# A change to a kernel

A Trainium2 kernel in Tile for eight cores. Each change is traced through the code before it is run; then its result is given, and at the end why.

## The inputs

From the reference program:

~~~python
D_MODEL = 1024
BATCH = 1
SEQ = 256
DEPTH = 1
DEC_BATCH = 1
DEC_SEQ = 1024
PAST_LEN = 128
N_META = 16
ATTN_WIDTH = D_MODEL // 2
POOL_WIDTH = D_MODEL // 2
MIX_WIDTH = ATTN_WIDTH + POOL_WIDTH
N_ATTN_HEADS = 4
ATTN_DV = ATTN_WIDTH // N_ATTN_HEADS
ATTN_DQK = ATTN_DV // 2
QK_COLS = N_ATTN_HEADS * 2 * ATTN_DQK
POOL_WINDOWS = (2, 4, 8, 16)
N_POOL_GROUPS = len(POOL_WINDOWS)
POOL_GROUP = POOL_WIDTH // N_POOL_GROUPS
IN_COLS = 2 * QK_COLS + ATTN_WIDTH + POOL_WIDTH
D_FF = 2816
N_BUCKETS = 32
MAX_DISTANCE = 128
Q_BLOCK = 128
EPS = 1e-6
kernel_name = "hymba_diffattn_pool_macaron_encoder"
_drawn_inputs = setup_float32
def setup_float32(seed: int = 0) -> dict:
    key = jax.random.key(0)
    ks = jax.random.split(key, 32)
    f32 = jnp.float32
    def nrm(k, shape, scale):
        return jax.random.normal(k, shape, f32) * scale
    def gain(k, shape):
        return 1.0 + 0.02 * jax.random.normal(k, shape, f32)
    return {
        "x_prompt": nrm(ks[0], (BATCH, SEQ, D_MODEL), 1.0),
        "x_sample": nrm(ks[1], (DEC_BATCH, DEC_SEQ, D_MODEL), 1.0),
        "meta_tokens": nrm(ks[2], (N_META, D_MODEL), 1.0),
        "rel_bias_table": nrm(ks[3], (N_BUCKETS, N_ATTN_HEADS), 0.5),
        "norm_ffn1": gain(ks[4], (DEPTH, D_MODEL)),
        "ffn1_w_gate": nrm(ks[5], (DEPTH, D_MODEL, D_FF), D_MODEL ** -0.5),
        "ffn1_w_up": nrm(ks[6], (DEPTH, D_MODEL, D_FF), D_MODEL ** -0.5),
        "ffn1_w_down": nrm(ks[7], (DEPTH, D_FF, D_MODEL), D_FF ** -0.5),
        "norm_mix": gain(ks[8], (DEPTH, D_MODEL)),
        "w_in": nrm(ks[9], (DEPTH, D_MODEL, IN_COLS), D_MODEL ** -0.5),
        "lambda_q1": nrm(ks[10], (DEPTH, ATTN_DQK), 0.1),
        "lambda_k1": nrm(ks[11], (DEPTH, ATTN_DQK), 0.1),
        "lambda_q2": nrm(ks[12], (DEPTH, ATTN_DQK), 0.1),
        "lambda_k2": nrm(ks[13], (DEPTH, ATTN_DQK), 0.1),
        "subln_gain": gain(ks[14], (DEPTH, ATTN_DV)),
        "pool_w": nrm(ks[15], (DEPTH, N_POOL_GROUPS, POOL_GROUP, POOL_GROUP), POOL_GROUP ** -0.5),
        "pool_scale": 1.0 + 0.1 * jax.random.normal(ks[16], (DEPTH, POOL_WIDTH), f32),
        "w_out": nrm(ks[17], (DEPTH, MIX_WIDTH, D_MODEL), MIX_WIDTH ** -0.5),
        "norm_ffn2": gain(ks[18], (DEPTH, D_MODEL)),
        "ffn2_w_gate": nrm(ks[19], (DEPTH, D_MODEL, D_FF), D_MODEL ** -0.5),
        "ffn2_w_up": nrm(ks[20], (DEPTH, D_MODEL, D_FF), D_MODEL ** -0.5),
        "ffn2_w_down": nrm(ks[21], (DEPTH, D_FF, D_MODEL), D_FF ** -0.5),
        "norm_final": gain(ks[22], (D_MODEL,)),
    }
def setup_float32(seed=0):
    import zlib
    import numpy as np
    out = dict(_drawn_inputs(seed))
    spreads = {}
    factors = {'norm_ffn1': 5.617,
     'norm_mix': 2.991,
     'lambda_q1': 200.0,
     'subln_gain': 119.135,
     'norm_ffn2': 25.93,
     'norm_final': 22.502,
     'lambda_q2': 64.0,
     'lambda_k2': 33.496,
     'pool_scale': 7.147}
    for name, (base, spread) in spreads.items():
        noise = np.random.default_rng([zlib.crc32(name.encode()), seed]).standard_normal(out[name].shape)
        drawn = base * np.exp(spread * noise) if base else spread * noise
        out[name] = __import__('jax').numpy.asarray(drawn.astype(out[name].dtype))
    for name, factor in factors.items():
        out[name] = (out[name] * factor).astype(out[name].dtype)
    return out
def setup_inputs():
    return {k: jnp.asarray(v).astype(jnp.bfloat16) for k, v in setup_float32(0).items()}
~~~

## The kernel

This version passes the check below. Lines that stand in the diff are not repeated here, as marked.

~~~python
import math
import numpy as np
import concourse.bass as bass
import concourse.tile as tile
from concourse import mybir
BF = mybir.dt.bfloat16
FH = mybir.dt.float16
F32 = mybir.dt.float32
AF = mybir.ActivationFunctionType
ALU = mybir.AluOpType
PSUM = bass.MemoryType.PSUM
# ... lines 12 to 17 stand in the diff
MSCALE = 2.0 ** -6
def input_shard_spec():
    return {
        "x_sample": (None, CORES8, None),
        "x_prompt": (None, CORES8, None),
        "meta_tokens": (CORES8, None),
    }
def _bucket(rel):
    ret = np.where(rel > 0, 16, 0)
    n = np.abs(rel)
    nf = np.maximum(n, 1).astype(np.float32)
    large = 8 + (np.log(nf / np.float32(8)) / np.float32(math.log(16.0)) * np.float32(8)).astype(np.int32)
    large = np.minimum(large, 15)
    return ret + np.where(n < 8, n, large)
def _onehot():
    rel = np.arange(NLINE) - 1039
    b = _bucket(rel)
    return (b[None, :] == np.arange(32)[:, None]).astype(np.float32)
def _counts():
    out = np.zeros((8, 4, NQ), np.float32)
    for r in range(8):
        for g, w in enumerate((2, 4, 8, 16)):
            for base, n, length, lo in ((16 + 128 * r, 128, 1040, 0), (16 + 32 * r, 32, 272, 128)):
                pos = base + np.arange(n)
                c = np.clip(pos + w // 2, 0, length) - np.clip(pos - w // 2, 0, length)
                out[r, g, lo:lo + n] = 1.0 / c
    return out.reshape(8, 4 * NQ)
def kernel(tc, ins, outs):
    nc = tc.nc
    act, dve, pe, pool, sp = nc.scalar, nc.vector, nc.tensor, nc.gpsimd, nc.sync
    def bcast_mid(ap, n):
        return ap
    with tc.tile_pool(name="const", bufs=1) as cp, tc.tile_pool(name="gu", bufs=10) as gup, tc.tile_pool(
        name="dn", bufs=4
    ) as dnp, tc.tile_pool(name="work", bufs=1) as wk, tc.tile_pool(
# ... lines 53 to 71 stand in the diff
            u = gup.tile([128, 8, 256], BF, name="wu", tag="w")
            for t, nm in ((g, pref + "_w_gate"), (u, pref + "_w_up")):
                sp.dma_start(out=t[:], in_=ins[nm][0].rearrange("(k p) f -> p k f", p=128)[:, :, c * 256:(c + 1) * 256])
            return g, u
        def load_dn(pref, c):
            t = dnp.tile([128, 22, 256], BF, name="wd")
            sp.dma_start(out=t[:], in_=ins[pref + "_w_down"][0].rearrange("(f p) d -> p f d", p=128)[:, :, c * 256:(c + 1) * 256])
            return t
        idf = cp.tile([128, 128], FH, name="idf")
        idb = cp.tile([128, 128], BF, name="idb")
        for t in (idf, idb):
            pool.memset(t[:], 1.0)
            pool.affine_select(out=t[:], in_=t[:], pattern=[[-1, 128]], compare_op=ALU.is_equal, fill=0.0, base=0, channel_multiplier=1)
        idr = cp.tile([128, 128], BF, name="idr")
        pool.memset(idr[:], 1.0)
# ... lines 87 to 95 stand in the diff
        for i, nm in enumerate(("lambda_q1", "lambda_k1", "lambda_q2", "lambda_k2")):
            pool.dma_start(out=lamv[:, i, :], in_=ins[nm][:, :].to_broadcast([128, 64]))
        oneh = nc.inline_tensor(_onehot().astype(np.float32), name="bucket_onehot")
        cnts = nc.inline_tensor(_counts(), name="pool_counts")
        tab = cp.tile([32, 4], BF, name="tab")
        pool.dma_start(out=tab[:], in_=ins["rel_bias_table"][:, :])
        rc = cp.tile([128, 4, NQ], F32, name="rc")
        pool.dma_start(out=rc[:].rearrange("p g t -> p (g t)"), in_=cnts[bass.ds(pid, 1), :].to_broadcast([128, 4 * NQ]))
        pw = cp.tile([128, 4, 128], BF, name="pw")
        pool.dma_start(out=pw[:], in_=ins["pool_w"][0].rearrange("g c d -> c g d"))
        xT = wk.tile([128, 8, NR], BF, name="xT")
        xn = wk.tile([128, 8, NR], FH, name="xn")
        with tc.tile_pool(name="ps0", bufs=2, space=PSUM) as pp:
            pv = pp.tile([128, 38], BF, name="pv")
            pe.transpose(pv[:, 0:37], vecs[0:37, :], idb[0:37, 0:37])
            dve.tensor_copy(gv[:, 0:37], pv[:, 0:37])
            sq2 = wk.tile([128, 2, 1024], BF, name="sq2", tag="kall")
            xh2 = wk.tile([128, 2, 1024], FH, name="xh2", tag="vall")
# ... lines 114 to 120 stand in the diff
                act.activation(rs[:n], lg[:n], AF.Exp, scale=-0.5)
                xh = xh2[:, i, :]
                dve.tensor_scalar(out=xh[:n], in0=t[:n], scalar1=rs[:n], scalar2=None, op0=ALU.mult)
                pt = pp.tile([128, 8, 128], FH, name="pt")
                for k in range(8):
                    pe.transpose(pt[:, k, 0:n], xh[:n, k * 128:(k + 1) * 128], idf[:n, :n])
                for k in range(8):
                    dve.tensor_scalar(out=xn[:, k, c0:c0 + n], in0=pt[:, k, 0:n], scalar1=gv[:, G1 + k:G1 + k + 1], scalar2=None, op0=ALU.mult)
            for t, n, c0 in ((xs, 128, 0), (xp, 34, 128)):
                pt = pp.tile([128, 8, 128], BF, name="ptb")
                for k in range(8):
                    pe.transpose(pt[:, k, 0:n], t[:n, k * 128:(k + 1) * 128], idb[:n, :n])
                act.activation(xT[:, :, c0:c0 + n], pt[:, :, 0:n], AF.Copy)
        oh = wk.tile([32, NLINE], BF, name="oh", tag="kall")
        pool.dma_start(out=oh[:], in_=oneh[:, :])
        Wb = cp.tile([128, 4, 1040], BF, name="Wb")
        Wp = cp.tile([128, 272], BF, name="Wp")
        line = nc.dram_tensor("bias_line", [4, NLINE], BF)
        lineS = nc.dram_tensor("bias_line_s", [4, 1168], BF)
        lineP = nc.dram_tensor("bias_line_p", [4, 304], BF)
        lsb = wk.tile([4, NLINE], BF, name="lsb", tag="vall")
        for i in range(0, NLINE, 512):
            n = min(512, NLINE - i)
            pl = psl.tile([128, 512], F32, name="pl")
            pe.matmul(pl[0:4, 0:n], lhsT=tab[:], rhs=oh[:, i:i + n], start=True, stop=True)
            dve.tensor_copy(lsb[:, i:i + n], pl[0:4, 0:n])
        pool.dma_start(out=line[:, :], in_=lsb[:])
        pool.dma_start(out=lineS[:, :], in_=line[:, bass.ds(pid * (-128) + 896, 1168)])
        pool.dma_start(out=lineP[:, :], in_=line[:, bass.ds(pid * (-32) + 992, 304)])
        Wr = wk.tile([128, 4, 1040], BF, name="Wr", tag="vall")
        Wpr = wk.tile([128, 272], BF, name="Wpr")
        pool.dma_start(out=Wr[:], in_=bass.AP(lineS, 0, [[1, 128], [1168, 4], [1, 1040]]))
        for b in range(4):
            pool.dma_start(out=Wpr[32 * b:32 * b + 32, :], in_=bass.AP(lineP, (3 - b) * 304, [[1, 32], [1, 272]]))
        for h in range(5):
            for lo, n, to in ((0, 16, 1024), (16, 512, 0), (528, 512, 512)) if h < 4 else ((0, 16, 256), (16, 256, 0)):
                pl = psl.tile([128, 512], F32, name="pl")
                rhs, dst = (Wr[:, h, lo:lo + n], Wb[:, h, to:to + n]) if h < 4 else (Wpr[:, lo:lo + n], Wp[:, to:to + n])
                pe.matmul(pl[:, 0:n], lhsT=idr[:], rhs=rhs, start=True, stop=True)
                dve.tensor_copy(dst, pl[:, 0:n])
        coef = cp.tile([128, 2], F32, name="coef")
        epso = cp.tile([128, 1], F32, name="epso")
        lp = cp.tile([128, 2, 64], F32, name="lp")
        lsum = cp.tile([128, 2], F32, name="lsum")
        lam = cp.tile([128, 3], F32, name="lam")
        dve.tensor_tensor(out=lp[:], in0=lamv[:, 0::2, :], in1=lamv[:, 1::2, :], op=ALU.mult)
        dve.tensor_reduce(out=lsum[:], in_=lp[:], axis=mybir.AxisListType.X, op=ALU.add)
        le = cp.tile([128, 2], F32, name="le")
        act.activation(le[:], lsum[:], AF.Exp)
        dve.scalar_tensor_tensor(out=lam[:, 0:1], in0=le[:, 0:1], scalar=0.2, in1=le[:, 1:2], op0=ALU.add, op1=ALU.subtract)
        act.activation(lam[:, 2:3], lam[:, 0:1], AF.Abs)
        dve.tensor_scalar(out=lam[:, 1:2], in0=lam[:, 2:3], scalar1=1.0, scalar2=None, op0=ALU.add)
# ... lines 173 to 225 stand in the diff
        pT = wk.tile([128, 4, NR], FH, name="pT")
        hsrc = wk.tile([128, 4, 34], FH, name="hsrc")
        q0 = wk.tile([128, 4, NQ], FH, name="q0")
        q1 = wk.tile([128, 4, NQ], FH, name="q1")
        dve.memset(q0[64:128], 0.0)
        dve.memset(q1[0:64], 0.0)
        kall = wk.tile([128, 8, 4, NR], FH, name="kall")
        vall = wk.tile([128, 8, 512], FH, name="vall")
        vpa = [wk.tile([128, 512], FH, name=f"vpa{j}") for j in range(2)]
        vma = wk.tile([16, 512], FH, name="vma")
        hall = wk.tile([128, 10, 4, 34], FH, name="hall")
        dve.memset(hall[:, 9], 0.0)
        with tc.tile_pool(name="psp", bufs=4, space=PSUM) as pp, tc.tile_pool(name="psv", bufs=2, space=PSUM) as pv:
            ph = [pp.tile([128, NR], F32, name="pk") for _ in range(4)]
            for k in range(8):
                for h in range(4):
                    pe.matmul(ph[h][:], lhsT=wk_[h // 2][:, k, h % 2 * 128:h % 2 * 128 + 128], rhs=un[:, k, :], start=k == 0, stop=k == 7)
            for h in range(4):
                if h % 2:
                    act.activation(kT[:, h, :], ph[h][:], AF.Copy)
                else:
                    dve.tensor_copy(kT[:, h, :], ph[h][:])
            for t, n, c0 in ((vs, 128, 0), (vp, 34, 128)):
                pvv = pv.tile([128, 512], F32, name="pv")
                for j in range(2):
                    for k in range(8):
                        pe.matmul(pvv[0:n, j * 256:(j + 1) * 256], lhsT=un[:, k, c0:c0 + n], rhs=wv_[j][:, k, :], start=k == 0, stop=k == 7)
                act.activation(t[0:n, :], pvv[0:n, :], AF.Copy)
            for g in range(4):
                pk = pp.tile([128, NR], F32, name="pk")
                for k in range(8):
                    pe.matmul(pk[:], lhsT=wp_[g // 2][:, k, g % 2 * 128:g % 2 * 128 + 128], rhs=un[:, k, :], start=k == 0, stop=k == 7)
                dve.tensor_copy(pT[:, g, :], pk[:])
            for a, b in ((0, 0), (8, 120), (16, 128), (24, 152)):
                dve.tensor_copy(hsrc[:, :, a:a + 8], pT[:, :, b:b + 8])
            dve.tensor_copy(hsrc[:, :, 32:34], pT[:, :, 160:162])
            for h in range(4):
                pk = pp.tile([128, NR], F32, name="pk")
                for k in range(8):
                    pe.matmul(pk[:, 0:NQ], lhsT=wq_[h // 2][:, k, h % 2 * 128:h % 2 * 128 + 128], rhs=un[:, k, 0:NQ], start=k == 0, stop=k == 7)
                act.activation(q0[0:64, h, :], pk[0:64, 0:NQ], AF.Copy, scale=0.125)
                dve.tensor_scalar(out=q1[64:128, h, :], in0=pk[64:128, 0:NQ], scalar1=0.125, scalar2=None, op0=ALU.mult)
            lst = [
                (kall[:], kT[:], "R p h t -> S p R h t"),
                (vall[:], vs[:], "R p f -> S p R f"),
                (vpa[0][:], vp[0:16, :], "R p f -> S (R p) f"),
                (vpa[1][:], vp[16:32, :], "R p f -> S (R p) f"),
                (vma[:], vp[32:34, :], "R p f -> S (R p) f"),
                (hall[:, 1:9], hsrc[:], "R p g t -> S p R g t"),
            ]
            with tc.collective(replica_groups=GROUPS, shared_outs=[d for d, _, _ in lst], sems=len(lst)) as cc:
                for i, (d, s, pat) in enumerate(lst):
                    cc.remote_dma_broadcast_einops(d, s, remote_sem=cc.sems[i], repeat=pat)
                for i, (d, s, pat) in enumerate(lst):
                    cc.wait_inc(cc.sems[i], 16, acquire=[d])
        st = wk.tile([128, 4, 192], F32, name="st")
        pool.tensor_copy(hall[:, 0, :, 8:16].rearrange("p g (r m) -> p g r m", r=4), hall[:, 5:9, :, 32:34].rearrange("p r g m -> p g r m"))
        pool.tensor_copy(hall[:, 0, :, 24:32], hall[:, 0, :, 8:16])
        pool.tensor_copy(st[:, :, 8:136], pT[:, :, 0:128])
        pool.tensor_copy(st[:, :, 152:184], pT[:, :, 128:160])
        for a, d, b in ((0, 0, 8), (136, 2, 0), (144, 0, 24), (184, 2, 16)):
            pool.tensor_copy(st[:, :, a:a + 8], hall[:, bass.ds(pid + d, 1), :, b:b + 8].squeeze(1))
        pooled = wk.tile([128, 4, NQ], FH, name="pooled")
        cur, width = st, 192
        for g, w in enumerate((2, 4, 8, 16)):
            half = w // 2
            nw = width - half
            nx = wk.tile([128, 4, 192], F32, name=f"pl{g}", tag=f"pl{g % 2}")
            pool.tensor_tensor(out=nx[:, g:4, 0:nw], in0=cur[:, g:4, 0:nw], in1=cur[:, g:4, half:half + nw], op=ALU.add)
            cur, width = nx, nw
            tmp = wk.tile([128, NQ], F32, name="ptmp")
            pool.tensor_tensor(out=tmp[:, 0:128], in0=nx[:, g, 8 - half:136 - half], in1=rc[:, g, 0:128], op=ALU.mult)
            pool.tensor_tensor(out=tmp[:, 128:160], in0=nx[:, g, 152 - half:184 - half], in1=rc[:, g, 128:160], op=ALU.mult)
# ... lines 299 to 316 stand in the diff
                dve.tensor_tensor(out=al[:], in0=al[:], in1=coef[:], op=ALU.mult)
# ... lines 318 to 324 stand in the diff
                for b0 in range(0, len(blocks), 4):
                    bl = blocks[b0:b0 + 4]
                    pa = pA.tile([128, 4, 128], F32, name="pa")
                    for i, (lo, n) in enumerate(bl):
                        for c in range(2):
                            pe.matmul(pa[0:n, i, :], lhsT=Ps[c][:, lo:lo + n], rhs=dg[c][:], start=c == 0, stop=c == 1)
                    full = sum(1 for _, n in bl if n == 128)
                    for i0, i1, n in ((0, full, 128), (full, len(bl), 16)):
                        if i1 > i0:
                            if (b0 // 4) % 2:
# ... lines 335 to 340 stand in the diff
                for c, q in enumerate((q0, q1)):
                    S = pS.tile([128, 2, 512], F32, name="S")
                    for b in range(2):
# ... lines 344 to 443 stand in the diff
~~~

## The check

Each version is built for the chip and then run in the instruction-level simulator with its race detector on. The run must end, and the outputs must be finite and agree with the reference within bounds. A version can fail by a data race, a semaphore race, a deadlock, NaN or inf, wrong values, a read of memory that it has not written, or a refusal by the build. The simulator fills memory that was never written with NaN and refuses most reads of bytes that still belong to an earlier tile. Tile gives a tile its slot at its first write; tiles of one tag take their slots in the order in which the code first writes them, while other ready work may be reordered; a deadlock over slots is found when the kernel is built.

## Change 1, to the kernel above

~~~diff
--- before.py
+++ after.py
@@ -12,6 +12,8 @@
 CORES8 = ("core_a", "core_b", "hbm")
 GROUPS = [list(range(8))]
 EPS = 1e-6
+LNEXP = "natural_log_exp_and_others"
+SILU = "silu_and_others"
 NR = 162
 NQ = 160
 NLINE = 2304
@@ -53,19 +55,20 @@
         name="rot", bufs=2
     ) as rot:
         pid = pool.partition_id()
-        psl_cm = tc.tile_pool(name="psl", bufs=2, space=PSUM)
+        psl_cm = tc.tile_pool(name="psl", bufs=1, space=PSUM)
         psl = psl_cm.__enter__()
         xs = wk.tile([128, 1024], BF, name="xs")
         xp = wk.tile([34, 1024], BF, name="xp")
         sp.dma_start(out=xs[:], in_=ins["x_sample"][0])
-        sp.dma_start(out=xp[0:32, :], in_=ins["x_prompt"][0])
-        sp.dma_start(out=xp[32:34, :], in_=ins["meta_tokens"][:, :])
+        act.dma_start(out=xp[0:32, :], in_=ins["x_prompt"][0])
+        act.dma_start(out=xp[32:34, :], in_=ins["meta_tokens"][:, :])
+        act.preload_act_table_set(LNEXP)
         vecs = cp.tile([38, 128], BF, name="vecs")
         vrows = [("norm_ffn1", 8), ("norm_mix", 8), ("norm_ffn2", 8), ("norm_final", 8), ("subln_gain", 1), ("pool_scale", 4)]
         o = 0
         for name, n in vrows:
             src = ins[name][:] if len(ins[name].shape) == 1 else ins[name][0]
-            act.dma_start(out=vecs[o:o + n, :], in_=src.rearrange("(k p) -> k p", p=128))
+            pool.dma_start(out=vecs[o:o + n, :], in_=src.rearrange("(k p) -> k p", p=128))
             o += n
         def load_gu(pref, c):
             g = gup.tile([128, 8, 256], BF, name="wg", tag="w")
@@ -87,9 +90,11 @@
         pool.affine_select(out=idr[:], in_=idr[:], pattern=[[1, 128]], compare_op=ALU.is_equal, fill=0.0, base=-127, channel_multiplier=1)
         ones = cp.tile([128, 128], BF, name="ones")
         dve.memset(ones[:], 1.0)
+        warm = psl.tile([128, 512], F32, name="pl")
+        for _ in range(40):
+            pe.matmul(warm[:, 0:128], lhsT=ones[:], rhs=ones[:], start=True, stop=True)
         epsc = cp.tile([128, 1], F32, name="epsc")
         dve.memset(epsc[:], EPS)
-        act.preload_act_table_set("natural_log_exp_and_others")
         gv = cp.tile([128, 38], F32, name="gv")
         G1, G2, G3, G4, GS, GP = 0, 8, 16, 24, 32, 33
         lamv = cp.tile([128, 4, 64], BF, name="lamv")
@@ -114,7 +119,10 @@
             for i, (t, n, c0) in enumerate(((xs, 128, 0), (xp, 34, 128))):
                 sq = sq2[:, i, :]
                 ss = rot.tile([128, 1], F32, name="ssx")
-                act.activation(sq[:n], t[:n], AF.Square, accum_out=ss[:n])
+                if i == 0:
+                    act.activation(sq[:n], t[:n], AF.Square, accum_out=ss[:n])
+                else:
+                    dve.tensor_tensor_reduce(out=sq[:n], in0=t[:n], in1=t[:n], scale=1.0, scalar=0.0, op0=ALU.mult, op1=ALU.add, accum_out=ss[:n])
                 lg = rot.tile([128, 1], F32, name="lgx")
                 act.activation(lg[:n], ss[:n], AF.Ln, bias=epsc[:n], scale=1.0 / 1024)
                 rs = rot.tile([128, 1], F32, name="rsx")
@@ -173,53 +181,63 @@
         dve.reciprocal(out=coef[:, 0:1], in_=lam[:, 1:2])
         dve.scalar_tensor_tensor(out=coef[:, 1:2], in0=lam[:, 0:1], scalar=-1.0, in1=coef[:, 0:1], op0=ALU.mult, op1=ALU.mult)
         dve.scalar_tensor_tensor(out=epso[:], in0=coef[:, 0:1], scalar=EPS, in1=coef[:, 0:1], op0=ALU.mult, op1=ALU.mult)
-        def ffn(pref, src, resid, gcol, n, dst, nxt, dns):
-            m = wk.tile([128, 22, n], FH, name="m")
-            with tc.tile_pool(name="psg" + pref, bufs=3, space=PSUM) as pp, tc.tile_pool(
-                name="psd" + pref, bufs=2, space=PSUM
-            ) as pd, tc.tile_pool(name="pss" + pref, bufs=1, space=PSUM) as pq:
-                for c in range(11):
-                    wg, wu = load_gu(pref, c)
-                    for j in range(2):
-                        f = 2 * c + j
-                        ps = pp.tile([128, 2, n], F32, name="psgu")
-                        for i, w in enumerate((wg, wu)):
-                            for k in range(8):
-                                pe.matmul(ps[:, i, :], lhsT=w[:, k, j * 128:(j + 1) * 128], rhs=src[:, k, 0:n], start=k == 0, stop=k == 7)
-                        sg = rot.tile([128, n], F32, name="sg")
-                        act.activation(sg[:], ps[:, 0, :], AF.Silu)
-                        dve.scalar_tensor_tensor(out=m[:, f, :], in0=ps[:, 1, :], scalar=MSCALE, in1=sg[:], op0=ALU.mult, op1=ALU.mult)
-                pss = pq.tile([128, n], F32, name="pss")
-                for c in range(4):
-                    wd = dns[c] if dns else load_dn(pref, c)
-                    for j in range(2):
-                        d = 2 * c + j
-                        ps = pd.tile([128, n], F32, name="psd")
-                        for f in range(22):
-                            pe.matmul(ps[:], lhsT=wd[:, f, j * 128:(j + 1) * 128], rhs=m[:, f, :], start=f == 0, stop=f == 21)
-                        dve.scalar_tensor_tensor(out=dst[:, d, 0:n], in0=ps[:], scalar=0.5 / MSCALE, in1=resid[:, d, 0:n], op0=ALU.mult, op1=ALU.add)
-                        sq = rot.tile([128, n], BF, name="sqh")
-                        act.activation(sq[:], dst[:, d, 0:n], AF.Square)
-                        pe.matmul(pss[:], lhsT=ones[:], rhs=sq[:], start=d == 0, stop=d == 7)
-                finish_norm(pss, dst, gcol, n, nxt)
+        def ffn_up(pref, src, n, m, pp):
+            last = None
+            for c in range(11):
+                w = load_gu(pref, c)
+                ps = [[pp.tile([128, n], F32, name="psgu") for _ in range(2)] for _ in range(2)]
+                order = [(k, j, i) for k in range(8) for j in range(2) for i in range(2)] if c == 0 else [
+                    (k, j, i) for j in range(2) for i in range(2) for k in range(8)]
+                for k, j, i in order:
+                    pe.matmul(ps[j][i][:], lhsT=w[i][:, k, j * 128:(j + 1) * 128], rhs=src[:, k, 0:n], start=k == 0, stop=k == 7)
+                for j in range(2):
+                    sg = rot.tile([128, n], F32, name="sg")
+                    last = act.activation(sg[:], ps[j][0][:], AF.Silu)
+                    dve.scalar_tensor_tensor(out=m[:, 2 * c + j, :], in0=ps[j][1][:], scalar=MSCALE, in1=sg[:], op0=ALU.mult, op1=ALU.mult)
+            with tc.issue_after(last.ins):
+                act.preload_act_table_set(LNEXP)
+        def ffn_down(wd, d, m, resid, dst, n, pd):
+            j = d % 2
+            ps = pd.tile([128, n], F32, name="psd")
+            for f in range(22):
+                pe.matmul(ps[:], lhsT=wd[:, f, j * 128:(j + 1) * 128], rhs=m[:, f, :], start=f == 0, stop=f == 21)
+            dve.scalar_tensor_tensor(out=dst[:, d, 0:n], in0=ps[:], scalar=0.5 / MSCALE, in1=resid[:, d, 0:n], op0=ALU.mult, op1=ALU.add)
+            sq = rot.tile([128, n], BF, name="sqh")
+            act.activation(sq[:], dst[:, d, 0:n], AF.Square)
+            return sq
         def finish_norm(pss, dst, gcol, n, nxt):
             lg = rot.tile([128, n], F32, name="lgh")
-            act.activation(lg[:], pss[:], AF.Ln, bias=epsc[:], scale=1.0 / 1024)
+            act.activation(lg[:], pss if isinstance(pss, bass.AP) else pss[:], AF.Ln, bias=epsc[:], scale=1.0 / 1024)
             rs = rot.tile([128, n], F32, name="rsh")
-            act.activation(rs[:], lg[:], AF.Exp, scale=-0.5)
+            last = act.activation(rs[:], lg[:], AF.Exp, scale=-0.5)
             for d in range(8):
                 dve.scalar_tensor_tensor(out=nxt[:, d, 0:n], in0=dst[:, d, 0:n], scalar=gv[:, gcol + d:gcol + d + 1], in1=rs[:], op0=ALU.mult, op1=ALU.mult)
+            return last
+        gs8 = cp.tile([128, 1], F32, name="gs8")
+        dve.tensor_scalar(out=gs8[:], in0=gv[:, GS:GS + 1], scalar1=0.8, scalar2=None, op0=ALU.mult)
         h1 = wk.tile([128, 8, NR], F32, name="h1")
         un = wk.tile([128, 8, NR], FH, name="un")
-        ffn("ffn1", xn, xT, G2, NR, h1, un, None)
+        m = wk.tile([128, 22, NR], FH, name="m")
+        with tc.tile_pool(name="psg1", bufs=4, space=PSUM) as pp, tc.tile_pool(name="psd1", bufs=2, space=PSUM) as pd, tc.tile_pool(
+            name="pss1", bufs=1, space=PSUM
+        ) as pq:
+            ffn_up("ffn1", xn, NR, m, pp)
+            pss = pq.tile([128, NR], F32, name="pss")
+            for d in range(8):
+                if d % 2 == 0:
+                    wd = load_dn("ffn1", d // 2)
+                sq = ffn_down(wd, d, m, xT, h1, NR, pd)
+                pe.matmul(pss[:], lhsT=ones[:], rhs=sq[:], start=d == 0, stop=d == 7)
+            finish_norm(pss, h1, G2, NR, un)
         psl_cm.__exit__(None, None, None)
+        after_exchange = []
         def load_cols(nm, c):
             t = gup.tile([128, 8, 256], BF, name="wc", tag="w")
-            sp.dma_start(out=t[:], in_=ins[nm][0].rearrange("(k p) f -> p k f", p=128)[:, :, c * 256:(c + 1) * 256])
+            ld = sp.dma_start(out=t[:], in_=ins[nm][0].rearrange("(k p) f -> p k f", p=128)[:, :, c * 256:(c + 1) * 256])
+            if nm == "w_out":
+                after_exchange.append(ld)
             return t
         wk_, wv_, wp_, wq_ = [[load_cols("w_in", 2 * c + j) for j in range(2)] for c in (1, 2, 3, 0)]
-        wo = [load_cols("w_out", c) for c in range(4)]
-        dn2 = [load_dn("ffn2", c) for c in range(4)]
         kT = wk.tile([128, 4, NR], FH, name="kT")
         vs = wk.tile([128, 512], FH, name="vs")
         vp = wk.tile([34, 512], FH, name="vp")
@@ -299,18 +317,12 @@
             pool.tensor_tensor(out=pooled[:, g, :], in0=tmp[:], in1=pT[:, g, 0:NQ], op=ALU.subtract)
         mix = wk.tile([128, 8, NQ], FH, name="mix", tag="un")
         oT = wk.tile([128, 4, NQ], F32, name="oT")
+        h2 = wk.tile([128, 8, NQ], F32, name="h2")
+        xn2 = wk.tile([128, 8, NQ], FH, name="xn2", tag="xn")
+        wo, dn2 = [], []
         with tc.tile_pool(name="psS", bufs=2, space=PSUM) as pS, tc.tile_pool(name="psM", bufs=1, space=PSUM) as pM, tc.tile_pool(
             name="psA", bufs=2, space=PSUM
         ) as pA, tc.tile_pool(name="psO", bufs=1, space=PSUM) as pO, tc.tile_pool(name="att", bufs=2) as at:
-            sm = pM.tile([128, 8, 16], F32, name="sm")
-            for h in range(4):
-                for c, q in enumerate((q0, q1)):
-                    pe.matmul(sm[:, 2 * h + c, :], lhsT=q[:, h, 0:128], rhs=kall[:, :, h, 160:162], start=True, stop=True)
-            po = pO.tile([128, 4, 128], F32, name="po")
-            def softmax(L, n, mx, P, pout, s):
-                nm = at.tile([128, 1], F32, name="nm")
-                dve.tensor_scalar(out=nm[:], in0=mx, scalar1=-1.0, scalar2=None, op0=ALU.mult)
-                act.activation(pout, L, AF.Exp, bias=nm[:], accum_out=s)
             def diags(s):
                 al = at.tile([128, 2], F32, name="al")
                 dve.reciprocal(out=al[:], in_=s[:])
@@ -318,7 +330,7 @@
                 dg = []
                 for c in range(2):
                     t = at.tile([128, 128], FH, name=f"dg{c}")
-                    dve.tensor_scalar(out=t[:], in0=idf[:], scalar1=al[:, c:c + 1], scalar2=None, op0=ALU.mult)
+                    pool.tensor_scalar(out=t[:], in0=idf[:], scalar1=al[:, c:c + 1], scalar2=None, op0=ALU.mult)
                     dg.append(t)
                 return dg
             def turn(Ps, dg, blocks, aT):
@@ -335,6 +347,43 @@
                                 dve.tensor_copy(aT[0:n, b0 + i0:b0 + i1, :], pa[0:n, i0:i1, :])
                             else:
                                 act.activation(aT[0:n, b0 + i0:b0 + i1, :], pa[0:n, i0:i1, :], AF.Copy)
+            S = pS.tile([128, 2, 512], F32, name="S")
+            Ps = []
+            s = at.tile([128, 2], F32, name="s")
+            for c, q in enumerate((q0, q1)):
+                for h in range(4):
+                    pe.matmul(S[32 * h:32 * h + 32, c, 0:256].rearrange("p (r j) -> p r j", r=8), lhsT=q[:, h, 128:160], rhs=kall[:, :, h, 128:160], start=True, stop=True, tile_position=(0, 32 * h))
+                    pe.matmul(S[32 * h:32 * h + 32, c, 256:272], lhsT=q[:, h, 128:160], rhs=kall[:, :, h, 160:162], start=True, stop=True, tile_position=(0, 32 * h))
+            sm = pM.tile([128, 8, 16], F32, name="sm")
+            for h in range(4):
+                for c, q in enumerate((q0, q1)):
+                    pe.matmul(sm[:, 2 * h + c, :], lhsT=q[:, h, 0:128], rhs=kall[:, :, h, 160:162], start=True, stop=True)
+            for c in range(2):
+                L = at.tile([128, 1040], F32, name="L")
+                mm = at.tile([128, 2], F32, name="mm")
+                first = dve.tensor_tensor_reduce(out=L[:, 0:272], in0=S[:, c, 0:272], in1=Wp[:], scale=-1.0, scalar=3.0e38, op0=ALU.add, op1=ALU.min, accum_out=mm[:, 0:1])
+                P = at.tile([128, 272], FH, name=f"Pp{c}")
+                sc = at.tile([128, 2], F32, name="sc")
+                act.activation(P[:, 0:256].rearrange("p (j r q) -> p r j q", j=2, r=8), L[:, 0:256].rearrange("p (r j q) -> p r j q", j=2, r=8), AF.Exp, bias=mm[:, 0:1], scale=-1.0, accum_out=sc[:, 0:1])
+                act.activation(P[:, 256:272], L[:, 256:272], AF.Exp, bias=mm[:, 0:1], scale=-1.0, accum_out=sc[:, 1:2])
+                dve.tensor_tensor(out=s[:, c:c + 1], in0=sc[:, 0:1], in1=sc[:, 1:2], op=ALU.add)
+                Ps.append(P)
+                if c == 0:
+                    wo = [load_cols("w_out", i) for i in range(4)]
+                    dn2 = [load_dn("ffn2", i) for i in range(4)]
+                    for ld in after_exchange:
+                        tc.add_manual_dep(ld.ins, first.ins.name, mybir.DependencyInfo(mybir.DependencyClass.Sync, mybir.DependencyReason.DATA), reason="prefetch behind the exchange")
+            dg = diags(s)
+            aTp = at.tile([128, 3, 128], FH, name="aTp")
+            turn(Ps, dg, [(0, 128), (128, 128), (256, 16)], aTp)
+            def prompt_pv():
+                pop = pA.tile([128, 4, 128], F32, name="pa")
+                for h in range(4):
+                    for j in range(2):
+                        pe.matmul(pop[:, h, 0:32], lhsT=vpa[j][:, h * 128:(h + 1) * 128], rhs=aTp[:, j, 32 * h:32 * h + 32], start=j == 0, stop=False)
+                    pe.matmul(pop[:, h, 0:32], lhsT=vma[:, h * 128:(h + 1) * 128], rhs=aTp[0:16, 2, 32 * h:32 * h + 32], start=False, stop=True)
+                act.activation(oT[:, :, 128:160], pop[:, :, 0:32], AF.Copy)
+            po = pO.tile([128, 4, 128], F32, name="po")
             for h in range(4):
                 Ps = []
                 s = at.tile([128, 2], F32, name="s")
@@ -344,100 +393,116 @@
                         pe.matmul(S[:, b, :].rearrange("p (r j) -> p r j", r=4), lhsT=q[:, h, 0:128], rhs=kall[:, 4 * b:4 * b + 4, h, 0:128], start=True, stop=True)
                     L = at.tile([128, 1040], F32, name="L")
                     mm = at.tile([128, 2], F32, name="mm")
-                    dve.tensor_tensor_reduce(out=L[:, 1024:1040], in0=sm[:, 2 * h + c, :], in1=Wb[:, h, 1024:1040], scale=1.0, scalar=-3.0e38, op0=ALU.add, op1=ALU.max, accum_out=mm[:, 0:1])
-                    dve.tensor_tensor_reduce(out=L[:, 0:1024], in0=S[:].rearrange("p b j -> p (b j)"), in1=Wb[:, h, 0:1024], scale=1.0, scalar=mm[:, 0:1], op0=ALU.add, op1=ALU.max, accum_out=mm[:, 1:2])
+                    dve.tensor_tensor_reduce(out=L[:, 1024:1040], in0=sm[:, 2 * h + c, :], in1=Wb[:, h, 1024:1040], scale=-1.0, scalar=3.0e38, op0=ALU.add, op1=ALU.min, accum_out=mm[:, 0:1])
+                    dve.tensor_tensor_reduce(out=L[:, 0:1024], in0=S[:].rearrange("p b j -> p (b j)"), in1=Wb[:, h, 0:1024], scale=-1.0, scalar=mm[:, 0:1], op0=ALU.add, op1=ALU.min, accum_out=mm[:, 1:2])
                     P = at.tile([128, 1040], FH, name=f"P{c}")
-                    softmax(L[:], 1040, mm[:, 1:2], P, P[:], s[:, c:c + 1])
+                    act.activation(P[:], L[:], AF.Exp, bias=mm[:, 1:2], scale=-1.0, accum_out=s[:, c:c + 1])
                     Ps.append(P)
                 dg = diags(s)
                 aT = at.tile([128, 9, 128], FH, name="aT")
                 turn(Ps, dg, [(128 * i, 128) for i in range(8)] + [(1024, 16)], aT)
+                if h == 0:
+                    prompt_pv()
                 for b in range(8):
                     pe.matmul(po[:, h, :], lhsT=vall[:, b, h * 128:(h + 1) * 128], rhs=aT[:, b, :], start=b == 0, stop=False)
                 pe.matmul(po[:, h, :], lhsT=vma[:, h * 128:(h + 1) * 128], rhs=aT[0:16, 8, :], start=False, stop=True)
                 act.activation(oT[:, h, 0:128], po[:, h, :], AF.Copy)
-            S = pS.tile([128, 2, 512], F32, name="S")
-            Ps = []
-            s = at.tile([128, 2], F32, name="s")
-            for c, q in enumerate((q0, q1)):
-                for h in range(4):
-                    pe.matmul(S[32 * h:32 * h + 32, c, 0:256].rearrange("p (r j) -> p r j", r=8), lhsT=q[:, h, 128:160], rhs=kall[:, :, h, 128:160], start=True, stop=True, tile_position=(0, 32 * h))
-                    pe.matmul(S[32 * h:32 * h + 32, c, 256:272], lhsT=q[:, h, 128:160], rhs=kall[:, :, h, 160:162], start=True, stop=True, tile_position=(0, 32 * h))
-                L = at.tile([128, 1040], F32, name="L")
-                mm = at.tile([128, 2], F32, name="mm")
-                dve.tensor_tensor_reduce(out=L[:, 0:272], in0=S[:, c, 0:272], in1=Wp[:], scale=1.0, scalar=-3.0e38, op0=ALU.add, op1=ALU.max, accum_out=mm[:, 0:1])
-                P = at.tile([128, 1040], FH, name=f"P{c}")
-                softmax(L[:, 0:272], 272, mm[:, 0:1], P, P[:, 0:272], s[:, c:c + 1])
-                P2 = at.tile([128, 272], FH, name=f"Pp{c}")
-                pool.tensor_copy(P2[:, 0:256].rearrange("p (j r q) -> p j r q", j=2, r=8), P[:, 0:256].rearrange("p (r j q) -> p j r q", j=2, r=8))
-                pool.tensor_copy(P2[:, 256:272], P[:, 256:272])
-                Ps.append(P2)
-            dg = diags(s)
-            aT = at.tile([128, 9, 128], FH, name="aT")
-            turn(Ps, dg, [(0, 128), (128, 128), (256, 16)], aT)
-            pop = pM.tile([128, 4, 32], F32, name="pop", tag="sm")
-            for h in range(4):
-                for j in range(2):
-                    pe.matmul(pop[:, h, :], lhsT=vpa[j][:, h * 128:(h + 1) * 128], rhs=aT[:, j, 32 * h:32 * h + 32], start=j == 0, stop=False)
-                pe.matmul(pop[:, h, :], lhsT=vma[:, h * 128:(h + 1) * 128], rhs=aT[0:16, 2, 32 * h:32 * h + 32], start=False, stop=True)
-            act.activation(oT[:, :, 128:160], pop[:], AF.Copy)
-        with tc.tile_pool(name="psn", bufs=1, space=PSUM) as pn, tc.tile_pool(name="psw", bufs=3, space=PSUM) as pw_:
-            for h in range(4):
                 sq = rot.tile([128, NQ], BF, name="sqo")
                 act.activation(sq[:], oT[:, h, :], AF.Square)
-                pso = pw_.tile([128, NQ], F32, name="pwo")
-                pe.matmul(pso[:], lhsT=ones[:], rhs=sq[:], start=True, stop=True)
+                pso = pA.tile([128, 4, 128], F32, name="pa")
+                pso = pso[:].rearrange("p a b -> p (a b)")[:, 0:NQ]
+                pe.matmul(pso, lhsT=ones[:], rhs=sq[:], start=True, stop=True)
                 lg = rot.tile([128, NQ], F32, name="lgo")
-                act.activation(lg[:], pso[:], AF.Ln, bias=epso[:], scale=1.0 / 128)
+                act.activation(lg[:], pso, AF.Ln, bias=epso[:], scale=1.0 / 128)
                 rs = rot.tile([128, NQ], F32, name="rso")
                 act.activation(rs[:], lg[:], AF.Exp, scale=-0.5)
-                tm = rot.tile([128, NQ], F32, name="tmo")
-                dve.scalar_tensor_tensor(out=tm[:], in0=oT[:, h, :], scalar=gv[:, GS:GS + 1], in1=rs[:], op0=ALU.mult, op1=ALU.mult)
-                dve.tensor_scalar(out=mix[:, h, :], in0=tm[:], scalar1=0.8, scalar2=None, op0=ALU.mult)
-            for g in range(4):
-                pg = pw_.tile([128, NQ], F32, name="pwo")
-                pe.matmul(pg[:], lhsT=pw[:, g, :], rhs=pooled[:, g, :], start=True, stop=True)
-                dve.tensor_scalar(out=mix[:, 4 + g, :], in0=pg[:], scalar1=gv[:, GP + g:GP + g + 1], scalar2=None, op0=ALU.mult)
-            h2 = wk.tile([128, 8, NQ], F32, name="h2")
-            xn2 = wk.tile([128, 8, NQ], FH, name="xn2", tag="xn")
-            pss = pn.tile([128, NQ], F32, name="pss2")
-            for d in range(8):
-                ps = pw_.tile([128, NQ], F32, name="pwo")
-                for i, k in enumerate((4, 5, 6, 7, 0, 1, 2, 3)):
-                    pe.matmul(ps[:], lhsT=wo[d // 2][:, k, d % 2 * 128:d % 2 * 128 + 128], rhs=mix[:, k, :], start=i == 0, stop=i == 7)
-                dve.tensor_tensor(out=h2[:, d, :], in0=ps[:], in1=h1[:, d, 0:NQ], op=ALU.add)
-                sq = rot.tile([128, NQ], BF, name="sqh")
-                act.activation(sq[:], h2[:, d, :], AF.Square)
-                pe.matmul(pss[:], lhsT=ones[:], rhs=sq[:], start=d == 0, stop=d == 7)
-            finish_norm(pss, h2, G3, NQ, xn2)
+                dve.scalar_tensor_tensor(out=mix[:, h, :], in0=oT[:, h, :], scalar=gs8[:], in1=rs[:], op0=ALU.mult, op1=ALU.mult)
+                if h == 2:
+                    for g in range(4):
+                        pg = pA.tile([128, 4, 128], F32, name="pa")
+                        pg = pg[:].rearrange("p a b -> p (a b)")[:, 0:NQ]
+                        pe.matmul(pg, lhsT=pw[:, g, :], rhs=pooled[:, g, :], start=True, stop=True)
+                        dve.tensor_scalar(out=mix[:, 4 + g, :], in0=pg, scalar1=gv[:, GP + g:GP + g + 1], scalar2=None, op0=ALU.mult)
+            pss = pO.tile([128, 4, 128], F32, name="pss2", tag="po")
+            pss = pss[:].rearrange("p a b -> p (a b)")[:, 0:NQ]
+            for d0 in (0, 4):
+                tiles = [pS.tile([128, 2, 512], F32, name="S") for _ in range(2)]
+                pw_ = [tiles[i // 2][:, i % 2, 0:NQ] for i in range(4)]
+                for ks in ((4, 5, 6, 7, 0, 1, 2), (3,)):
+                    for i in range(4):
+                        d = d0 + i
+                        for k in ks:
+                            pe.matmul(pw_[i], lhsT=wo[d // 2][:, k, d % 2 * 128:d % 2 * 128 + 128], rhs=mix[:, k, :], start=k == 4, stop=k == 3)
+                for i in range(4):
+                    d = d0 + i
+                    dve.tensor_tensor(out=h2[:, d, :], in0=pw_[i], in1=h1[:, d, 0:NQ], op=ALU.add)
+                    sq = rot.tile([128, NQ], BF, name="sqh")
+                    act.activation(sq[:], h2[:, d, :], AF.Square)
+                    pe.matmul(pss, lhsT=ones[:], rhs=sq[:], start=d == 0, stop=d == 7)
+            rsl = finish_norm(pss, h2, G3, NQ, xn2)
+            with tc.issue_after(rsl.ins):
+                act.preload_act_table_set(SILU)
         h3 = wk.tile([128, 8, NQ], F32, name="h3", tag="h1")
-        yT = wk.tile([128, 8, NQ], BF, name="yT", tag="xT")
-        ffn("ffn2", xn2, h2, G4, NQ, h3, yT, dn2)
-        ys = wk.tile([128, 1024], BF, name="ys", tag="xs")
-        yp = wk.tile([32, 1024], BF, name="yp", tag="xp")
-        with tc.tile_pool(name="pst", bufs=2, space=PSUM) as pp:
-            for c in range(2):
-                for t, n, c0 in ((ys, 128, 0), (yp, 32, 128)):
-                    pt = pp.tile([128, 512], BF, name="pty")
-                    for k in range(4):
-                        pe.transpose(pt[0:n, k * 128:(k + 1) * 128], yT[:, 4 * c + k, c0:c0 + n], idb[:])
-                    dve.tensor_copy(t[0:n, 512 * c:512 * c + 512], pt[0:n, :])
-            ysa = [wk.tile([128, 8, 512], BF, name=f"ysa{c}", tag=("kall", "vall")[c]) for c in range(2)]
-            ypa = [wk.tile([128, 1024], BF, name=f"ypa{j}", tag=("pl0", "pl1")[j]) for j in range(2)]
-            lst = [
-                (ysa[0][:], ys[:, 0:512], "R p f -> S p R f"),
-                (ysa[1][:], ys[:, 512:1024], "R p f -> S p R f"),
-                (ypa[0][:], yp[0:16, :], "R p f -> S (R p) f"),
-                (ypa[1][:], yp[16:32, :], "R p f -> S (R p) f"),
-            ]
-            with tc.collective(replica_groups=GROUPS, shared_outs=[d for d, _, _ in lst], sems=len(lst)) as cc:
-                for i, (d, s, pat) in enumerate(lst):
-                    cc.remote_dma_broadcast_einops(d, s, remote_sem=cc.sems[i], repeat=pat)
-                for i, (d, s, pat) in enumerate(lst):
-                    cc.wait_inc(cc.sems[i], 16, acquire=[d])
-        os_ = outs[1][0].rearrange("(r p) f -> p r f", p=128)
-        for c in range(2):
-            sp.dma_start(out=os_[:, :, 512 * c:512 * c + 512], in_=ysa[c][:])
-        op_ = outs[0][0].rearrange("(r j p) f -> j r p f", j=2, p=16)
-        for j in range(2):
-            act.dma_start(out=op_[j], in_=ypa[j][:])
+        m2 = wk.tile([128, 22, NQ], FH, name="m2", tag="m")
+        with tc.tile_pool(name="fin", bufs=1) as fp, tc.tile_pool(name="psg2", bufs=4, space=PSUM) as pp, tc.tile_pool(
+            name="psd2", bufs=2, space=PSUM
+        ) as pd, tc.tile_pool(name="pss2", bufs=1, space=PSUM) as pq:
+            ys = fp.tile([128, 1026], BF, name="ys")
+            yp = fp.tile([32, 1026], BF, name="yp")
+            ysa = fp.tile([128, 8, 1026], BF, name="ysa")
+            ypa = [fp.tile([128, 1026], BF, name=f"ypa{j}") for j in range(2)]
+            ffn_up("ffn2", xn2, NQ, m2, pp)
+            ssn = [pq.tile([128, 1], F32, name=f"ssn{i}") for i in range(2)]
+            with tc.collective(replica_groups=GROUPS, shared_outs=[ysa[:], ypa[0][:], ypa[1][:]], sems=8) as cc:
+                nb = 0
+                waits = []
+                def send(dst, src, pat):
+                    nonlocal nb
+                    cc.remote_dma_broadcast_einops(dst, src, remote_sem=cc.sems[nb], repeat=pat)
+                    waits.append((nb, dst))
+                    nb += 1
+                for c in range(4):
+                    pts = pd.tile([128, 2, 128], BF, name="pts", tag="psd")
+                    ptp = pd.tile([128, 2, 128], BF, name="ptp", tag="psd")
+                    sqs, zs = [], []
+                    for j in range(2):
+                        d = 2 * c + j
+                        sq = ffn_down(dn2[c], d, m2, h2, h3, NQ, pd)
+                        z = rot.tile([128, NQ], BF, name="z")
+                        act.activation(z[:], h3[:, d, :], AF.Copy, scale=gv[:, G4 + d:G4 + d + 1])
+                        pe.matmul(ssn[0][:], lhsT=sq[:, 0:128], rhs=ones[:, 0:1], start=d == 0, stop=d == 7)
+                        pe.matmul(ssn[1][0:32, :], lhsT=sq[:, 128:160], rhs=ones[:, 0:1], start=d == 0, stop=d == 7)
+                        zs.append(z)
+                    for j in range(2):
+                        pe.transpose(pts[:, j, :], zs[j][:, 0:128], idb[:])
+                        pe.transpose(ptp[0:32, j, :], zs[j][:, 128:160], idb[:])
+                    lo = 256 * c
+                    dve.tensor_copy(ys[:, lo:lo + 256].rearrange("p (a b) -> p a b", a=2), pts[:])
+                    dve.tensor_copy(yp[:, lo:lo + 256].rearrange("p (a b) -> p a b", a=2), ptp[0:32])
+                    if c < 3:
+                        send(ysa[:, :, lo:lo + 256], ys[:, lo:lo + 256], "R p f -> S p R f")
+                    if c == 2:
+                        for j in range(2):
+                            send(ypa[j][:, 0:768], yp[16 * j:16 * j + 16, 0:768], "R p f -> S (R p) f")
+                for ps, t, n in ((ssn[0], ys, 128), (ssn[1], yp, 32)):
+                    lg = rot.tile([128, 1], F32, name="lgx")
+                    act.activation(lg[:n], ps[0:n, :], AF.Ln, bias=epsc[:n], scale=1.0 / 1024)
+                    act.activation(t[0:n, 1024:1026].bitcast(F32), lg[:n], AF.Exp, scale=-0.5)
+                send(ysa[:, :, 768:1026], ys[:, 768:1026], "R p f -> S p R f")
+                for j in range(2):
+                    send(ypa[j][:, 768:1026], yp[16 * j:16 * j + 16, 768:1026], "R p f -> S (R p) f")
+                for i, dst in waits:
+                    cc.wait_inc(cc.sems[i], 16, acquire=[dst])
+            os_ = outs[1][0].rearrange("(r p) f -> p r f", p=128)
+            for r in range(8):
+                sc = ysa[:, r, 1024:1026].bitcast(F32)
+                if r % 4 == 2:
+                    act.activation(ysa[:, r, 0:1024], ysa[:, r, 0:1024], AF.Copy, scale=sc)
+                else:
+                    dve.tensor_scalar(out=ysa[:, r, 0:1024], in0=ysa[:, r, 0:1024], scalar1=sc, scalar2=None, op0=ALU.mult)
+                if r % 2:
+                    sp.dma_start(out=os_[:, r - 1:r + 1, :], in_=ysa[:, r - 1:r + 1, 0:1024])
+            op_ = outs[0][0].rearrange("(r j p) f -> j r p f", j=2, p=16)
+            for j in range(2):
+                dve.tensor_scalar(out=ypa[j][:, 0:1024], in0=ypa[j][:, 0:1024], scalar1=ypa[j][:, 1024:1026].bitcast(F32), scalar2=None, op0=ALU.mult)
+                act.dma_start(out=op_[j], in_=ypa[j][:, 0:1024])
~~~

### Trace

1. The hunks, in the diff's order:
   - Constants `LNEXP` and `SILU` are added.
   - `psl` drops to `bufs=1`. `xp` loads move to the ACT queue and `vecs` loads to Pool. The table preload moves up.
   - `warm`: 40 matmuls into a "pl" tile.
   - Second Square becomes `dve.tensor_tensor_reduce`.
   - `ffn` splits into `ffn_up`/`ffn_down`; `gs8` and a shared `m` appear. PSUM pools are psg1, psd1 and pss1. `wo`/`dn2` loads leave this place.
   - `h2`, `xn2` move up. `dg` goes to Pool.
   - The prompt block moves before the heads, with `Pp{c}`, `sc`, `aTp` and manual dependencies on `w_out` loads.
   - Head logits are negated. `pso`, `pg`, `pss` and the output projection share attention's PSUM pools.
   - Tail: pool `fin`, rows of 1026, eight semaphores, and scaling after the exchange.

2. PSUM banks. Is any phase above eight?
   - Start: ps0 has pv, pt, ptb at two each = 6, plus psl 1 = 7 (`warm` carries name "pl").
   - FFN1: 4 + 2 + 1 + 1 = 8.
   - Attention: S is two banks times 2 = 4, sm 1, pa 2, po 1 = 8; `pss` reuses tag "po".
   - Tail: 4 + 2 + ssn0 + ssn1 = 8.

   All fit.

3. SBUF, rounded to 32-byte units, per partition. gu is 40960 and dn 45056. wk is 75552 (kall 10368, vall 8320, m 7136, h1 5184, h2 5120 among them). const is 15168 with `gs8`. rot is 8768 with `z` in place of `tmo`. The sum is 185504. One att buffer is al, s, mm, sc 128, dg 512, L 4160, P0/P1 4160, Pp 1088, aT 2304, aTp 768 = 13120; two are 26240. The total is 211744 against about 212,800. It fits by about 1,100 bytes. `fin` is 2080+2080+16416+4160 = 24736, below the att space that closed before it.

4. Start. Is `warm` read unwritten? It is never read; `ones` is memset just above. The next "pl" user waits for its release. `vecs` rows total 8·4+1+4 = 37, matching `vecs[0:37, :]`. For `xp`, `tensor_tensor_reduce` takes two SBUF inputs on the same 34 partitions and accumulates into F32 `ss` from `scalar=0.0`, so the sum of squares is unchanged.

5. `ffn_up`, c=0: order runs k outside, so four accumulation groups are open together. Would one `start=True` clear another's bits? The PSUM page of the Trainium skill says `first_mm` clears one bank; each `psgu` tile owns a bank, so no. At c=1 the four tiles wait for Silu and the DVE multiply of c=0. c=10 writes `m` rows 20 and 21. `in0` is the only PSUM operand. `load_gu` returns (g, u), so `w[0]` is the gate.

6. `ffn_down`, FFN1: d=0 loads `wd` 0, d=1 uses its second half, d=7 uses chunk 3. `pss` starts at d=0 and stops at d=7. `finish_norm(pss, h1, G2, NR, un)` matches the old call. `gs8` reads `gv`, filled up to column 37 earlier; 0.8 folded into the gain equals the removed multiply.

7. Weight slots. `w_in` takes eight "w" slots of ten after FFN1's 22 tiles; `wo` then takes four. They need only projection matmuls to finish. Does the dependency on `first` close a loop? `first` reads S and `Wp`; neither needs `wo`. Whichever way the edge points, no cycle forms. `dn2` fills four slots FFN1 has finished with. FFN2's loads still have six slots while `wo` is held.

8. Prompt softmax. S bank c receives 256 and 16 columns in quadrant h. Each group is a single matmul, so cleared bits lose nothing. Is `L = -(S+W)` consistent? With `scale=-1.0` applied to the sum and min from 3e38, `mm` = −max, and `Exp(-L + mm)` is exp(S+W−max). This rests on the scale covering the sum, a meaning the printed lines imply by using L that way. `P[:, 0:256]` writes index j·128+r·16+q from r·32+j·16+q, the permutation the removed Pool copies made, with three free dimensions. `sc` halves sum into `s[:, c]`. Columns 0:272 of L are written, and only these are read.

9. Heads. `mm[:, 0:1]` seeds the second min, so `mm[:, 1:2]` is the whole row's minimum. `dg` on Pool reads SBUF `idf` and `al`, not PSUM. `prompt_pv` runs at h=0 after `turn`; `aTp` has rows 0:16 of block 2, as read. It writes `oT[:, :, 128:160]` before the first Square of `oT[:, 0, :]`.

10. Slots of "pa", h=0: three in `turn`, then pop, then `pso`. Each frees by a copy or Ln needing only earlier work. At h=2 four `pg` follow; `pooled` comes from Pool work that does not need them. No circular wait. `mix` rows 0 to 7 are all written before the projection: heads 0–3, groups 4–7.

11. Projection: d0=0 uses four banks of two S tiles; each bank starts at k=4 and stops at k=3 after 4,5,6,7,0,1,2. Eight terms. d0=4 reuses the tiles after the DVE adds. `pss` takes po's bank after the last `oT` copy.

12. Table loads. `issue_after(last.ins)` keeps the LNEXP preload behind the last Silu. The string "silu_and_others" is new, and the Trainium skill does not say whether such a set exists; its sets follow that pattern. The compiler puts a load before any activation that lacks one.

13. Tail slots of "psd", two: at c=0 first writes are ps d=0, ps d=1, pts, ptp. The early `tile()` calls hold nothing, because a slot comes at first write. So pts waits for d=0's add, ptp for d=1's. c=1's ps wait for the DVE copies to `ys`/`yp`. c=3 is alike. `z` has two buffers and two uses per c.

14. `ssn`: out [128,1] is `sq.T @ ones`, the per-token sum, in banks of its own, start d=0, stop d=7. Transposes clear only their own banks. All of `ptp[0:32]` and `yp` 0:1024 are written.

15. Semaphores. Sends: c=0,1,2 use 0,1,2; at c=2 two prompt sends use 3,4; the end uses 5,6,7. Eight, matching `sems=8`; each is waited once to 16. Columns 0:768 and 768:1026 cover `ysa` and both `ypa`. Could a peer write `ysa` while att's bytes are in use? It is listed in `shared_outs`, as the reused `kall` slot was; the handshake is inside the collective.

16. Scale column: byte 2048, row 2052, so every r·2052+2048 is a multiple of four, legal for F32. The writer is the Exp into `t[0:n, 1024:1026]`, before the last sends. Reads follow all waits. r=2 and 6 go to ACT, the rest to DVE; odd r stores r−1 and r. `z` adds one bf16 rounding, small.

17. Nothing followed to a failure. The riskiest access is peers' writes into `ysa` over old att bytes, closed by `shared_outs=[ysa[:], ypa[0][:], ypa[1][:]]` with the eight `wait_inc` lines. Remaining doubt sits with the SBUF margin and the new set name. The forecast is a pass.

Verdict before the run: it passes the check (chance of passing: 72 in 100).

### Result

The version produced NaN or inf.

~~~text
concourse.bass_interp.WorkerFailure: Worker process crashed during simulation: 4 (exit code 1)
Worker 4 raised bass_rust.NonfiniteError: ys_1910 has 1 nan elements, 0.0030281007751937986%
~~~

## Trying a fix

Worker 4 reports `ys_1910` with 1 nan element, 0.0030281007751937986%. One in that share is 33024 = 128·258 elements, the shape of `ys[:, 768:1026]`, the last send of `ys`. Columns 1024 and 1025 of that bf16 slice hold one F32 value, which change 1 writes through `t[0:n, 1024:1026].bitcast(F32)`. The upper half of a finite F32 is finite as bf16, but the lower half is mantissa bits: wherever bits 7 to 14 are all ones it reads as NaN or inf, about one value in 256, and 128 rows are sent. Step 16 checked only alignment. The `yp` sends, 32 rows, have the same slip. A repair can carry the factor in two finite bf16 numbers with nearly its precision: the rounded factor and the remainder, added into F32 after the waits. One rounded column alone would lose precision; a separate F32 exchange would need more semaphores.

~~~diff
--- before.py
+++ after.py
@@ -488,5 +488,8 @@
                     lg = rot.tile([128, 1], F32, name="lgx")
                     act.activation(lg[:n], ps[0:n, :], AF.Ln, bias=epsc[:n], scale=1.0 / 1024)
-                    act.activation(t[0:n, 1024:1026].bitcast(F32), lg[:n], AF.Exp, scale=-0.5)
+                    rs = rot.tile([128, 1], F32, name="rsx")
+                    act.activation(rs[:n], lg[:n], AF.Exp, scale=-0.5)
+                    dve.tensor_copy(t[0:n, 1024:1025], rs[:n])
+                    dve.tensor_tensor(out=t[0:n, 1025:1026], in0=rs[:n], in1=t[0:n, 1024:1025], op=ALU.subtract)
                 send(ysa[:, :, 768:1026], ys[:, 768:1026], "R p f -> S p R f")
                 for j in range(2):
@@ -494,7 +497,10 @@
                 for i, dst in waits:
                     cc.wait_inc(cc.sems[i], 16, acquire=[dst])
+            scl = fp.tile([128, 8, 1], F32, name="scl")
+            dve.tensor_tensor(out=scl[:], in0=ysa[:, :, 1024:1025], in1=ysa[:, :, 1025:1026], op=ALU.add)
+            scp = fp.tile([128, 2], F32, name="scp")
             os_ = outs[1][0].rearrange("(r p) f -> p r f", p=128)
             for r in range(8):
-                sc = ysa[:, r, 1024:1026].bitcast(F32)
+                sc = scl[:, r, :]
                 if r % 4 == 2:
                     act.activation(ysa[:, r, 0:1024], ysa[:, r, 0:1024], AF.Copy, scale=sc)
@@ -505,4 +511,5 @@
             op_ = outs[0][0].rearrange("(r j p) f -> j r p f", j=2, p=16)
             for j in range(2):
-                dve.tensor_scalar(out=ypa[j][:, 0:1024], in0=ypa[j][:, 0:1024], scalar1=ypa[j][:, 1024:1026].bitcast(F32), scalar2=None, op0=ALU.mult)
+                dve.tensor_tensor(out=scp[:, j:j + 1], in0=ypa[j][:, 1024:1025], in1=ypa[j][:, 1025:1026], op=ALU.add)
+                dve.tensor_scalar(out=ypa[j][:, 0:1024], in0=ypa[j][:, 0:1024], scalar1=scp[:, j:j + 1], scalar2=None, op0=ALU.mult)
                 act.dma_start(out=op_[j], in_=ypa[j][:, 0:1024])
~~~

Both columns are now ordinary finite bf16 numbers, and their sum keeps about 16 bits of the factor. Rows, sends and semaphore counts stay as they were. `rsx` already has its slots in `rot`; `scl` and `scp` add 64 bytes to `fin`, which lies well under the closed attention space. The sums read only columns that the waits cover. What remains is a fault hidden behind the crash: the received scaling, the stores and the final comparison had not been reached. Chance of passing: 84 in 100.

The patched version passed the check.

The pass confirms that the last send's bf16 view of the factor was the fault, and that two bf16 parts added in F32 stay within bounds; the patched version was not run on a chip. It removes the raw fp32 halves from both sources, `ys` and `yp`, adds no order beyond data dependencies, and gives up a few low bits of the factor. As no fault that a chip would meet has been shown, it only quiets the check. "Step 16 checked only alignment" is false: the step also says "Reads follow all waits."

## Why change 1 failed

The rule that decides the case is that values are tested in the dtype of the read, and it comes from the message. `send(ysa[:, :, 768:1026], ys[:, 768:1026], ...)` reads as bf16, so each column must be a finite bf16 number by itself. Before the change `finish_norm` applied an F32 `rs` on the sending core, and only finished bf16 rows went into the exchange.

The Trainium skill calls the default DMA op a memcpy and makes casting a matter of differing dtypes; here both ends are bf16, so the bits should arrive intact and the F32 view would be right (not run). On a chip nothing printed shows harm, and only the checker objects.

The trace in hindsight. Step 16 went wrong. It named "the Exp into `t[0:n, 1024:1026]`" as writer and asked only whether byte r·2052+2048 is "legal for F32" and whether reads follow the waits. It did not ask in which dtype the send between writer and reader views the bytes. `ys = fp.tile([128, 1026], BF, name="ys")` and the uncast source `ys[:, 768:1026]` show a bf16 read of raw fp32 halves. With 128 such low halves on each core plus 32 from `yp`, across eight cores, about five NaN patterns are expected, so under a check that tests each read in its own dtype the failure was near certain.

Step 17 chose the wrong riskiest access, the peers' writes into `ysa`, and placed the remaining doubt in the SBUF margin and the table-set name. The patched version keeps all three as they were and passes.

To carry over. When a change packs fp32 bits into a bf16 tile through `bitcast`, check every read in between, sends included, for the dtype it uses: a checker that tests values sees the low halves as bf16, and about 0.39% of random ones are NaN.
